# A change to a kernel

A Trainium2 kernel in raw Bass. Each change is traced through the code before it is run; then its result is given, and at the end why.

## The inputs

From the reference program:

~~~python
D_MODEL = 1024
BATCH = 1
SEQ = 256
DEPTH = 1
CHUNK = 64
EPS = 1e-6
MLA_HEADS = D_MODEL // 128
MLA_NOPE = 64
MLA_ROPE = 32
MLA_V = 64
Q_LORA = D_MODEL // 4
KV_LORA = D_MODEL // 8
ROPE_THETA = 10000.0
Q_BLOCK = 128
CA_HEADS = D_MODEL // 128
CA_DIM = 64
CA_LEFT = 8
CA_BAND = (CA_LEFT + 1) * CHUNK
REL_MAX = 256
REL_SIZE = CHUNK + REL_MAX
MIX_WIDTH = MLA_HEADS * MLA_V + CA_HEADS * CA_DIM
IN_WIDTH = Q_LORA + KV_LORA + MLA_ROPE + 3 * CA_HEADS * CA_DIM
N_EXPERTS = 32
TOP_K = 4
D_EXPERT = D_MODEL
SWIGLU_LIMIT = 7.0
SWIGLU_ALPHA = 1.702
ROW_BLOCK = 256
kernel_name = 'hybrid_mla_chunkattn_moe'
_drawn_inputs = setup_inputs
def setup_inputs(seed: int = 0) -> dict:
    key = jax.random.key(seed)
    ks = jax.random.split(key, 24)
    L, D, E, F = DEPTH, D_MODEL, N_EXPERTS, D_EXPERT
    nrm = lambda k, shape, s: jax.random.normal(k, shape, jnp.float32) * s
    gain = lambda k, shape: 1.0 + 0.02 * jax.random.normal(k, shape, jnp.float32)
    return {
        'x': nrm(ks[0], (BATCH, SEQ, D), 1.0),
        'c': nrm(ks[1], (BATCH, D), 1.0),
        'w_ada': nrm(ks[2], (L, D, 6 * D), D ** -0.5),
        'b_ada': nrm(ks[3], (L, 6 * D), 0.02),
        'g_pre_mix': gain(ks[4], (L, D)),
        'g_post_mix': gain(ks[5], (L, D)),
        'g_pre_ffn': gain(ks[6], (L, D)),
        'g_post_ffn': gain(ks[7], (L, D)),
        'w_in': nrm(ks[8], (L, D, IN_WIDTH), D ** -0.5),
        'g_q': gain(ks[9], (L, Q_LORA)),
        'w_qb': nrm(ks[10], (L, Q_LORA, MLA_HEADS * (MLA_NOPE + MLA_ROPE)), Q_LORA ** -0.5),
        'g_kv': gain(ks[11], (L, KV_LORA)),
        'w_kvb': nrm(ks[12], (L, KV_LORA, MLA_HEADS * (MLA_NOPE + MLA_V)), KV_LORA ** -0.5),
        'rel_bias': nrm(ks[13], (L, CA_HEADS, REL_SIZE), 0.5),
        'w_o': nrm(ks[14], (L, MIX_WIDTH, D), MIX_WIDTH ** -0.5),
        'w_router': nrm(ks[15], (L, D, E), D ** -0.5),
        'b_router': nrm(ks[16], (L, E), 0.01),
        'w_gu': nrm(ks[17], (L, E, D, 2 * F), D ** -0.5),
        'b_gu': nrm(ks[18], (L, E, 2 * F), 0.02),
        'w_down': nrm(ks[19], (L, E, F, D), F ** -0.5),
        'b_down': nrm(ks[20], (L, E, D), 0.02),
    }
def setup_inputs(seed=0):
    import zlib
    import numpy as np
    out = dict(_drawn_inputs(seed))
    spreads = {}
    factors = {'g_post_ffn': 6.283, 'g_q': 3.543, 'b_gu': 6.095, 'b_down': 8.0}
    for name, (base, spread) in spreads.items():
        noise = np.random.default_rng([zlib.crc32(name.encode()), seed]).standard_normal(out[name].shape)
        drawn = base * np.exp(spread * noise) if base else spread * noise
        out[name] = __import__('jax').numpy.asarray(drawn.astype(out[name].dtype))
    for name, factor in factors.items():
        out[name] = (out[name] * factor).astype(out[name].dtype)
    return out
~~~

## The kernel

This version passes the check below. Parts that the changes do not touch are left out, as marked.

~~~python
from contextlib import ExitStack
import numpy as np
import concourse.bass as bass
from concourse import mybir
ALU = mybir.AluOpType
ACT = mybir.ActivationFunctionType
AX = mybir.AxisListType
F32 = mybir.dt.float32
BF16 = mybir.dt.bfloat16
I32 = mybir.dt.int32
U32 = mybir.dt.uint32
P = 128
D = 1024
KC = D // P
SEQ = 256
TH = SEQ // P
CHUNK = 64
EPS = 1e-6
HEADS = 8
NOPE, ROPE, VD = 64, 32, 64
QK = NOPE + ROPE
HALF = ROPE // 2
QL, KVL = D // 4, D // 8
ZA = QL + KVL + ROPE
CAW = HEADS * 64
E = 32
F = D
TOPK = 4
LIMIT, ALPHA = 7.0, 1.702
NEG = -1e30
SLOT = 64
MAXBLK = SEQ // SLOT
JOBS = 64
UNIT = 4096
ARENA = 21600
UNITS = 6
RING = 9
TURN = 3
GU_UNITS = 4
SH1, SC1, GT1, SH2, SC2, GT2 = range(6)
GAINED = [SC1, GT1, SC2, GT2]
QW = D // 4
C_ID, C_MASK, C_IOTA, C_TRI, C_ROPE, C_TRIE, C_SEL3, C_J, C_EPS, C_END = np.cumsum(
    [0, P, 2 * P, SEQ, P, 2 * 2 * HALF, E + 1, E, 1, 1]).tolist()
SC_BANK = [0, 1, 6]
GROUPS = []
for mixer in range(2):
# ... lines 48 to 51 left out
def shape_constants():
    c = np.zeros((P, C_END), np.float32)
    p = np.arange(P)
    c[:, C_ID:C_ID + P] = np.eye(P)
    c[:CHUNK, C_MASK + P + CHUNK:C_MASK + 2 * P] = NEG
    c[:, C_IOTA:C_IOTA + SEQ] = np.arange(SEQ)
    c[:, C_TRI:C_TRI + P] = p[:, None] < p[None, :]
    inv = np.float32(10000.0) ** (-np.arange(HALF, dtype=np.float32) / np.float32(HALF))
    ang = np.arange(SEQ, dtype=np.float32)[:, None] * inv[None, :].astype(np.float32)
    for t in range(TH):
# ... lines 62 to 64 left out
    c[:3 * E, C_SEL3:C_SEL3 + E] = np.tile(np.eye(E), (3, 1))
# ... lines 66 to 68 left out
def build(nc, x, c, w_ada, b_ada, g_pre_mix, g_post_mix, g_pre_ffn, g_post_ffn, w_in, g_q, w_qb,
          g_kv, w_kvb, rel_bias, w_o, w_router, b_router, w_gu, b_gu, w_down, b_down, consts, out):
    ctx = ExitStack()
    with ctx:
        def sb(name, shape, dt=F32):
            return ctx.enter_context(nc.sbuf_tensor(name, shape, dt))
        def sem(name):
            return ctx.enter_context(nc.semaphore(name))
# ... lines 77 to 81 left out
        cst = sb("cst", [P, C_END])
# ... lines 83 to 85 left out
        b3 = sb("b3", [3 * E, 2 * F], BF16)
        small = sb("small", [P, 136])
        ident = cst[:, C_ID:C_ID + P]
        iota = cst[:, C_IOTA:C_IOTA + SEQ]
        tri = cst[:, C_TRI:C_TRI + P]
        eps = cst[:, C_EPS:C_EPS + 1]
        at = [0]
        def take(shape, dt=F32, start=None):
            n = int(np.prod(shape[1:]))
            w = n if dt != BF16 else (n + 1) // 2
            s = at[0] if start is None else start
            if start is None:
                at[0] += w
                assert at[0] <= ARENA, at[0]
            v = arena[0:shape[0], s:s + w]
            if dt != F32:
                v = v.bitcast(dt)
            if len(shape) == 3:
                v = v.rearrange("p (a b) -> p a b", a=shape[1])
            if len(shape) == 4:
                v = v.rearrange("p (a b c) -> p a b c", a=shape[1], b=shape[2])
            return v
# ... lines 108 to 139 left out
        bd = mod[0:E, 0:4, :].rearrange("p v n -> p (v n)")
        wr = gain[:, 0, :].rearrange("p (k e) -> p k e", k=KC)
        GT = gain[0:E, 1, :]
        at[0] = (RING - UNITS) * UNIT
        base_hb = at[0]
        hb = take([P, TH, 3, D], BF16)
        bc_gt2 = take([P, D])
        xgT = take([P, KC * SLOT])
        gm = take([P, 512])
        sg = take([P, 512])
        up1 = take([P, 512])
        act_b = take([P, 512])
        actT = take([P, 512])
        y_sb = take([P, 512])
        sel = take([P, TH, SLOT], BF16)
        selG = take([P, TH, 2, SLOT])
        selGT = take([P, SEQ])
        bsel = take([3 * E, SLOT], BF16)
        lg = take([P, TH, E])
        top = take([P, TH, 8])
        topi = take([P, TH, 8], U32)
        topf = take([P, TH, 8])
        gates = take([P, TH, 8])
        M = take([P, TH, E])
        G = take([P, TH, E])
        posm = take([P, TH, E])
        oh = take([P, TH, E])
        brt = take([P, E])
        nbc = take([E, 4])
        jt = take([JOBS, 72])
        tab = take([1, 256], I32)
        out_sb = take([P, TH, D], start=base_hb)
        T_J, T_NB, T_E, T_B = 0, E + 1, 2 * E + 1, 2 * E + 1 + JOBS
        cc, ecc, rcc = small[:, 0:8], small[:, 8:16], small[:, 16:24]
        cols = small[:, 24:40]
# ... lines 175 to 182 left out
        ps = ctx.enter_context(nc.psum_tensor("ps", [P, 8, 512], F32))
        L = {n: sem("in_" + n) for n in (
# ... lines 185 to 188 left out
        S = {n: sem(n) for n in (
# ... lines 190 to 192 left out
            "b3_ok", "sc_ps", "sc_sb", "max_ok", "exp_ok", "pT_ps", "pT_act", "pT_dve", "pv_ps", "o_ok", "oT_ps", "oT_act",
            "oT_dve", "bc_ps", "bc_sb", "wo_ps", "o_rms", "x1_ok", "x1_sq", "x1_rms", "h2_ok", "h2T_ps", "h2T_sb", "hb_ok", "hb_sub", "rows_clear",
            "lg_ps", "g_exp", "gate_ok", "G_ok", "cnt_ps", "nb_ok", "end_ps", "je_ok", "row_ps", "tab_ok", "pos_ok", "GT_ps",
            "GT_sb", "sum_clear", "chain_v", "chain_a", "chain_p",
            "sel_ok", "selG_ok", "gath_ps", "xg_ok", "gate_ps", "up_ok", "comb_ps", "selT_ps", "selT_sb", "gm_ok", "sig_ok", "act_ok",
            "actT_ps", "actT_sb", "y_sb", "f_rms", "res_ok", "stored")}
        arrived = [sem(f"unit_arrived{u}") for u in range(RING)]
        used = [sem(f"unit_used{u}") for u in range(UNITS)]
# ... lines 201 to 207 left out
        def ada_w(u):
            return ring[:, u:u + 2, :].rearrange("p a b -> p (a b)").rearrange("p (j n) -> p j n", j=KC)
# ... lines 210 to 215 left out
        w_om = ring[:, 4:6, :].rearrange("p a b -> p (a b)").rearrange("p (k n) -> p k n", k=KC)
        def place(m, u):
            return (UNITS * m + u) % RING
        def arrival(turn, m, u):
            return 16 * (UNITS * TURN // RING * turn + (UNITS * m + u) // RING + 1)
        def weights(m, u):
            return ring[:, place(m, u), :].rearrange("p (k n) -> p k n", k=2 if u < GU_UNITS else 4)
        def load(sp, e, m, u):
            if u < GU_UNITS:
                src = gu_v[bass.ds(e, 1), :, 2 * u:2 * u + 2, :]
            else:
                src = dn_v[bass.ds(e, 1), :, 4 * (u - GU_UNITS):4 * (u - GU_UNITS) + 4, :]
            sp.dma_start(weights(m, u), src.rearrange("a p k n -> p (a k) n")).then_inc(arrived[place(m, u)], 16)
        block = ctx.enter_context(nc.Block())
        @block.sync
        def _(sp):
            def ada(v):
                for half in (slice(0, KC // 2), slice(KC // 2, KC)):
                    sp.dma_start(ada_w(ada_at[v])[:, half, :],
                                 ada_v[:, half, v * D:(v + 1) * D]).then_inc(L[ada_in[v]][half.start // 4], 16)
# ... lines 236 to 288 left out
            def follow(e, m):
                jobs_done = sp.value_load(tab[0:1, bass.ds(T_J + 1 + e, 1)], min_val=1, max_val=JOBS)
                for u in range(UNITS):
                    ahead, nu = divmod(u + RING, UNITS)
                    if isinstance(e, int) and e + ahead >= E:
                        break
                    sp.wait_ge(used[u], jobs_done)
                    load(sp, e + ahead, (m + ahead) % TURN, nu)
# ... lines 297 to 305 left out
        def _(pool):
            chain = [0]
            def link(ins):
                chain[0] += 1
                ins.then_inc(S["chain_p"], 1)
                pool.wait_ge(S["chain_p"], chain[0])
            link(nc.gpsimd.memset(mod[:, :, :], 0.0))
            link(nc.gpsimd.memset(gain[:, :, :], 0.0))
            nc.gpsimd.memset(small[:, 131:132], 0.0).then_inc(S["rows_clear"], 1)
            pool.wait_ge(S["rows_clear"], 1)
            link(nc.gpsimd.memset(bias[0:CHUNK, :, 0:CHUNK], NEG))
            nc.gpsimd.memset(ones, 1.0).then_inc(S["ones_ok"], 1)
            pool.wait_ge(S["ones_ok"], 1)
            pool.wait_ge(L["bgu"], 48)
            r = b_gu_f
            link(nc.gpsimd.tensor_copy(b3[:, :], r))
            for first in (E, 2 * E):
                for i in range(first // E, 3):
                    rows = slice(i * E, (i + 1) * E)
                    link(nc.gpsimd.tensor_tensor(r[rows, :], r[rows, :], b3[rows, :], ALU.subtract))
                    link(nc.gpsimd.tensor_copy(b3[rows, :], r[rows, :]))
            nc.gpsimd.memset(small[:, 129:130], 0.0).then_inc(S["b3_ok"], 1)
            pool.wait_ge(S["mod_ok"], 6)
            pool.dma_start(wr, w_router[0].rearrange("(k p) n -> p k n", p=P)).then_inc(L["wr"], 16)
            pool.dma_start(brt, b_router.partition_broadcast(P)[:, 0, :]).then_inc(L["wr"], 16)
            pool.wait_ge(S["bc_ps"], 4)
            pool.dma_start(bd, b_down[0]).then_inc(L["bd"], 16)
            for t in range(TH):
                for i in range(2):
                    pool.wait_ge(S["hb_ok"], 3 * t + i + 1)
                    if i == 0:
                        pool.wait_ge(S["h2T_ps"], t + 1)
                    nc.gpsimd.tensor_tensor(h2[:, t, :], h2[:, t, :], hb[:, t, i, :],
                                            ALU.subtract).then_inc(S["hb_sub"], 1)
        @block.tensor
        def _(pe):
            mm = nc.tensor.matmul
            def transposes(blocks, dst):
                for i, (src, m) in enumerate(blocks):
                    last = nc.tensor.transpose(dst[0:m, i * P:(i + 1) * P], src, ident)
                return last
            def ada(v, bank, col, rows=range(KC)):
                w = ada_w(ada_at[v])
                for j in rows:
                    if j % 4 == 0 or j == rows[0]:
                        pe.wait_ge(L[ada_in[v]][j // 4], 16)
                    for g in range(4):
                        last = mm(ps[32 * g:32 * g + 32, bank, col:col + QW], silu_c[:, j, :],
                                  w[:, j, g * QW:(g + 1) * QW], start=(j == 0), stop=(j == KC - 1))
                if rows[-1] == KC - 1:
                    last.then_inc(S["ada_ps"], 1)
            def spread(v, bank):
                for g in range(4):
                    last = mm(ps[:, bank + g // 2, (g % 2) * QW:(g % 2 + 1) * QW],
                              ident[:, 32 * g:32 * g + 1].to_broadcast([P, P]), mod[:, v, :],
                              start=True, stop=True)
                last.then_inc(S["bc_ps"], 1)
# ... lines 363 to 440 left out
            def scores(i):
                mixer, b, heads = GROUPS[i]
                K = (b + 1) * P
# ... lines 444 to 456 left out
            def transposed(i):
                pe.wait_ge(S["exp_ok"], i + 1)
                if i >= 2:
                    pe.wait_ge(S["pT_act" if i % 2 == 0 else "pT_dve"], i // 2)
                transposes([(p_sb[:, i % 3, j * P:(j + 1) * P], P) for j in range(4)],
                           ps[:, 2 + i % 2, :]).then_inc(S["pT_ps"], 1)
# ... lines 463 to 524 left out
            mm(ps[:, 1, 2 * E:3 * E], ones.to_broadcast([P, P]), M[:, 0, :], start=False,
               stop=True).then_inc(S["cnt_ps"], 1)
            for t in range(TH):
                last = nc.tensor.transpose(ps[0:E, 2, t * P:(t + 1) * P], G[:, t, :], ident)
            last.then_inc(S["GT_ps"], 1)
            pe.wait_ge(S["nb_ok"], 1)
            nb = nbc[:, 0:1]
            trie = cst[0:E, C_TRIE:C_TRIE + E + 1]
            mm(ps[0:JOBS, 3, 0:E], nb.to_broadcast([E, JOBS]), trie[:, 1:E + 1], start=True, stop=True)
            mm(ps[0:JOBS, 3, E:2 * E], nb.to_broadcast([E, JOBS]), ident[0:E, 0:E], start=True,
               stop=True).then_inc(S["end_ps"], 1)
            pe.wait_ge(S["je_ok"], 1)
            mm(ps[0:1, 4, T_J:T_J + E + 1], nb, trie, start=True, stop=True)
            mm(ps[0:1, 4, T_NB:T_NB + E], nb, ident[0:E, 0:E], start=True, stop=True)
            mm(ps[0:1, 4, T_E:T_E + JOBS], jt[:, 64:65], ident[0:JOBS, 0:JOBS], start=True, stop=True)
            mm(ps[0:1, 4, T_B:T_B + JOBS], jt[:, 65:66], ident[0:JOBS, 0:JOBS], start=True,
               stop=True).then_inc(S["row_ps"], 1)
            GATE, UP, Y, TR = 4, 5, 6, 7
            def gather():
                for k in range(KC):
                    n = 0
                    for t in range(TH):
                        for i in range(3):
                            last = mm(ps[:, GATE, k * SLOT:(k + 1) * SLOT], hb[:, t, i, k * P:(k + 1) * P],
                                      sel[:, t, :], start=(n == 0), stop=(n == 5))
                            n += 1
                last.then_inc(S["gath_ps"], 1)
            def combine(done=None):
                for t in range(TH):
                    for n in range(2):
                        last = mm(ps[:, 2 * t + n, :], selGT[64 * n:64 * n + 64, t * P:(t + 1) * P],
                                  y_sb[64 * n:64 * n + 64, :], start=False, stop=True, skip_group_check=True)
                    if done is not None:
                        last.then_inc(done, 1)
            pe.wait_ge(S["hb_ok"], 3 * TH)
            pe.wait_ge(S["b3_ok"], 1)
            pe.wait_ge(S["tab_ok"], 1)
            pe.wait_ge(S["sel_ok"], 1)
            gather()
            def bias_down():
                pe.wait_ge(S["GT_sb"], 1)
                pe.wait_ge(L["bd"], 16)
                for t in range(TH):
                    for n in range(2):
                        mm(ps[:, 2 * t + n, :], GT[:, t * P:(t + 1) * P], bd[:, n * 512:(n + 1) * 512],
                           start=False, stop=True, skip_group_check=True)
            def expert(turn, m):
                e = turn * TURN + m
                blocks = pe.value_load(tab[0:1, bass.ds(T_NB + e, 1)], min_val=1, max_val=MAXBLK)
                before = pe.value_load(tab[0:1, bass.ds(T_J + e, 1)], min_val=0, max_val=JOBS)
                with pe.Fori(0, blocks) as blk:
                    job = pe.snap(before + blk)
                    pe.wait_ge(S["xg_ok"], job + 1)
                    for bank in range(2):
                        for g in range(2):
                            mm(ps[64 * g:64 * g + 64, GATE + bank, :], bsel,
                               b3[:, bank * F + 512 * g:bank * F + 512 * g + 512], start=True, stop=False)
                    for u in range(GU_UNITS):
                        pe.wait_ge(arrived[place(m, u)], arrival(turn, m, u))
                        last_unit = u == GU_UNITS - 1
                        seq = ([(bank, k) for bank in range(2) for k in range(2)] if last_unit else
                               [(bank, k) for k in range(2) for bank in range(2)])
                        for bank, k in seq:
                            kk = 2 * u + k
                            for g in range(2):
                                last = mm(ps[64 * g:64 * g + 64, GATE + bank, :], xgT[:, kk * SLOT:(kk + 1) * SLOT],
                                          weights(m, u)[:, k, bank * F + 512 * g:bank * F + 512 * g + 512],
                                          start=False, stop=(kk == KC - 1))
                            if last_unit and (bank, k) == (0, 1):
                                last.then_inc(S["gate_ps"], 1)
                        last.then_inc(used[u], 1)
                    pe.wait_ge(S["y_sb"], job + 1)
                    pe.wait_ge(S["sum_clear"], 1)
                    pe.wait_ge(S["selT_sb"], job + 1)
                    combine()
                    pe.wait_ge(S["selG_ok"], job + 1)
                    for t in range(TH):
                        last = nc.tensor.transpose(ps[:, Y, t * P:(t + 1) * P],
                                                   selG[:, t, :, :].rearrange("p a s -> p (a s)"), ident)
                    last.then_inc(S["selT_ps"], 1)
                    pe.wait_ge(S["act_ok"], job + 1)
                    transposes([(act_b[:, j * P:(j + 1) * P], P) for j in range(4)],
                               ps[:, TR, :]).then_inc(S["actT_ps"], 1)
                    pe.wait_ge(S["sel_ok"], job + 2)
                    gather()
                    pe.wait_ge(S["actT_sb"], job + 1)
                    pe.wait_ge(S["selT_sb"], job + 2)
                    for d in range(2):
                        pe.wait_ge(arrived[place(m, GU_UNITS + d)], arrival(turn, m, GU_UNITS + d))
                        for j in range(4):
                            for n in range(2):
                                last = mm(ps[64 * n:64 * n + 64, Y, :], actT[:, j * P + 64 * d:j * P + 64 * d + 64],
                                          weights(m, GU_UNITS + d)[:, j, 512 * n:512 * n + 512],
                                          start=(d == 0 and j == 0), stop=(d == 1 and j == 3))
                        last.then_inc(used[GU_UNITS + d], 1)
            with pe.Fori(0, E // TURN) as turn:
                for m in range(TURN):
                    expert(turn, m)
            for m in range(E % TURN):
                expert(E // TURN, m)
                if m == 0:
                    bias_down()
            total = pe.value_load(tab[0:1, T_J + E:T_J + E + 1], min_val=E, max_val=JOBS)
            pe.wait_ge(S["y_sb"], total + 1)
            combine(S["comb_ps"])
        @block.scalar
        def _(act):
            a = nc.scalar.activation
            chain = [0]
            def link(ins):
                chain[0] += 1
                ins.then_inc(S["chain_a"], 1)
                act.wait_ge(S["chain_a"], chain[0])
            act.dma_start(gq_col, g_q[0].rearrange("(k p) -> p k", p=P)).then_inc(L["gcol"], 16)
            act.dma_start(gkv_col, g_kv[0].rearrange("(k p) -> p k", p=P)).then_inc(L["gcol"], 16)
# ... lines 640 to 642 left out
            for t in range(TH):
                link(a(xn[:, t, :], xs[:, t, :], ACT.Square, accum_out=ssq[:, t:t + 1]))
            act.wait_ge(L["cst"], 16)
            a(rms[:, 0:2], ssq[:, 0:2], ACT.Sqrt, bias=eps, scale=1.0 / D).then_inc(S["x_rms"], 1)
            act.wait_ge(S["col_ok"], 1)
# ... lines 648 to 691 left out
            def exps(i):
                mixer, b, heads = GROUPS[i]
                K = (b + 1) * P
                act.wait_ge(S["max_ok"], i + 1)
                if i >= 3:
                    act.wait_ge(S["pT_ps"], i - 2)
                for n, h in enumerate(heads):
                    r = (2 * mixer + b) * HEADS + h
                    last = a(p_sb[:, i % 3, n * K:(n + 1) * K], s_sb[:, i % 3, n * K:(n + 1) * K], ACT.Exp,
                             bias=nmax[:, 4 * (i % 3) + n:4 * (i % 3) + n + 1], accum_out=rsum[:, r:r + 1])
                last.then_inc(S["exp_ok"], 1)
# ... lines 703 to 715 left out
            def row(i):
                act.wait_ge(S["bc_ps"], i + 1)
                b, dst = 2 * (i % 2), bc[i] if i < 3 else bc_gt2
                nc.scalar.copy(dst.rearrange("p (n c) -> p n c", n=2), ps[:, b:b + 2, :]).then_inc(S["bc_sb"], 1)
# ... lines 720 to 771 left out
        def _(dve):
            v = nc.vector
            chain = [0]
            def link(ins):
                chain[0] += 1
                ins.then_inc(S["chain_v"], 1)
                dve.wait_ge(S["chain_v"], chain[0])
# ... lines 779 to 788 left out
            def mod_row(i, vec, bank, col):
                dve.wait_ge(S["ada_ps"], i + 1)
                if i == 0:
                    dve.wait_ge(L["bada"], 16)
                    dve.wait_ge(L["gain"], 64)
                first = v.tensor_tensor(mod[:, vec, :], ps[:, bank, col:col + QW], mod[:, vec, :], ALU.add)
                if vec in GAINED:
                    link(first)
                    plus = 1.0 if vec in (SC1, SC2) else 0.0
                    first = v.scalar_tensor_tensor(mod[:, vec, :], mod[:, vec, :], plus,
                                                   gain[:, GAINED.index(vec), :], ALU.add, ALU.mult)
                first.then_inc(S["mod_ok"], 1)
# ... lines 801 to 820 left out
            def rotate(x1, x2, shape, t, tmp):
                cs = cst[:, C_ROPE + 2 * HALF * t:C_ROPE + 2 * HALF * t + HALF]
                sn = cst[:, C_ROPE + 2 * HALF * t + HALF:C_ROPE + 2 * HALF * (t + 1)]
                if len(shape) == 3:
                    cs, sn = cs.unsqueeze(1).to_broadcast(shape), sn.unsqueeze(1).to_broadcast(shape)
                v.tensor_tensor(tmp[0], x1, cs, ALU.mult)
                v.tensor_tensor(tmp[1], x2, sn, ALU.mult)
                v.tensor_tensor(tmp[2], x2, cs, ALU.mult)
                link(v.tensor_tensor(tmp[3], x1, sn, ALU.mult))
                v.tensor_tensor(x1, tmp[0], tmp[1], ALU.subtract)
                return v.tensor_tensor(x2, tmp[2], tmp[3], ALU.add)
# ... lines 832 to 905 left out
            for t in range(TH):
# ... lines 907 to 916 left out
                link(v.scalar_tensor_tensor(h2[:, t, :], xs[:, t, :], rstd[:, 2 + t:3 + t], bc[2],
                                            ALU.mult, ALU.mult))
                v.tensor_tensor(h2[:, t, :], h2[:, t, :], bc[1], ALU.add).then_inc(S["h2_ok"], 1)
            dve.wait_ge(S["lg_ps"], 1)
            dve.wait_ge(L["wr"], 32)
# ... lines 922 to 925 left out
            link(last)
            v.tensor_scalar(nb_neg, top[:, :, 0], -1.0, None, ALU.mult).then_inc(S["gate_ok"], 1)
            for t in range(TH):
                last = v.max_index(topi[:, t, :], top[:, t, :], lg[:, t, :])
# ... lines 930 to 947 left out
                        link(last)
            last.then_inc(S["G_ok"], 1)
            dve.wait_ge(S["cnt_ps"], 1)
            cnt = ps[0:E, 1, 0:1]
            for i in range(1, MAXBLK):
                last = v.tensor_scalar(nbc[:, i:i + 1], cnt, float(SLOT * i), None, ALU.is_gt)
            link(last)
            link(v.tensor_tensor(nbc[:, 1:2], nbc[:, 1:2], nbc[:, 2:3], ALU.add))
            v.scalar_tensor_tensor(nbc[:, 0:1], nbc[:, 1:2], 1.0, nbc[:, 3:4], ALU.add, ALU.add).then_inc(S["nb_ok"], 1)
            link(v.scalar_tensor_tensor(posm, ps[:, 1, E:3 * E].rearrange("p (t e) -> p t e", t=TH), 1.0, M,
                                        ALU.add, ALU.mult))
            v.tensor_scalar(posm, posm, -1.0, None, ALU.add).then_inc(S["pos_ok"], 1)
            dve.wait_ge(S["GT_ps"], 1)
            v.tensor_copy(GT, ps[0:E, 2, 0:SEQ]).then_inc(S["GT_sb"], 1)
            dve.wait_ge(S["end_ps"], 1)
            link(v.tensor_scalar(jt[:, 0:E], ps[0:JOBS, 3, 0:E], cst[0:JOBS, C_J:C_J + 1], None, ALU.is_le))
            link(v.tensor_tensor(jt[:, E:2 * E], jt[:, 0:E], ps[0:JOBS, 3, E:2 * E], ALU.mult))
            link(v.tensor_reduce(jt[:, 64:66], jt[:, 0:2 * E].rearrange("p (a e) -> p a e", a=2), AX.X, ALU.add))
            v.tensor_scalar(jt[:, 64:65], jt[:, 64:65], float(E - 1), None, ALU.min)
            link(v.tensor_tensor(jt[:, 65:66], cst[0:JOBS, C_J:C_J + 1], jt[:, 65:66], ALU.subtract))
            v.tensor_scalar(jt[:, 65:66], jt[:, 65:66], float(MAXBLK - 1), float(SLOT), ALU.min,
                            ALU.mult).then_inc(S["je_ok"], 1)
            dve.wait_ge(S["row_ps"], 1)
            v.tensor_copy(tab[:, 0:T_B + JOBS], ps[0:1, 4, 0:T_B + JOBS]).then_inc(S["tab_ok"], 1)
            dve.wait_ge(S["tab_ok"], 1)
            dve.wait_ge(S["pos_ok"], 1)
            def expert_and_slots(job):
                ex = dve.value_load(tab[0:1, bass.ds(T_E + job, 1)], min_val=0, max_val=E - 1)
                first = dve.value_load(tab[0:1, bass.ds(T_B + job, 1)], min_val=0, max_val=SEQ - SLOT)
                return ex, cst[:, bass.ds(C_IOTA + first, SLOT)]
            def select_tokens(ex, slots):
                v.tensor_copy(bsel, cst[0:3 * E, bass.ds(C_SEL3 + ex, 1)].to_broadcast([3 * E, SLOT]))
                for t in range(TH):
                    last = v.tensor_scalar(sel[:, t, :], slots, posm[:, t, bass.ds(ex, 1)], None, ALU.is_equal)
                last.then_inc(S["sel_ok"], 1)
            def select_gates(ex, slots):
                for t in range(TH):
                    last = v.tensor_scalar(selG[:, t, :, :], slots.unsqueeze(1).to_broadcast([P, 2, SLOT]),
                                           posm[:, t, bass.ds(ex, 1)], G[:, t, bass.ds(ex, 1)], ALU.is_equal, ALU.mult)
                last.then_inc(S["selG_ok"], 1)
            ex, slots = expert_and_slots(0)
            select_tokens(ex, slots)
            select_gates(ex, slots)
            v.memset(y_sb, 0.0).then_inc(S["y_sb"], 1)
            v.memset(selGT, 0.0).then_inc(S["selT_sb"], 1)
            v.memset(ps[:, 0:4, :], 0.0).then_inc(S["sum_clear"], 1)
            total = dve.value_load(tab[0:1, T_J + E:T_J + E + 1], min_val=E, max_val=JOBS)
            with dve.Fori(0, total) as job:
                ex, slots = expert_and_slots(job + 1)
                dve.wait_ge(S["gate_ps"], job + 1)
                v.tensor_scalar(gm, ps[:, 4, :], LIMIT, None, ALU.min).then_inc(S["gm_ok"], 1)
                select_tokens(ex, slots)
                dve.wait_ge(S["sig_ok"], job + 1)
                v.tensor_tensor(gm, gm, sg, ALU.mult)
                dve.wait_ge(used[GU_UNITS - 1], job + 1)
                v.tensor_scalar(up1, ps[:, 5, :], LIMIT, -LIMIT, ALU.min, ALU.max).then_inc(S["up_ok"], 1)
                dve.wait_ge(S["up_ok"], job + 1)
                v.scalar_tensor_tensor(act_b, up1, 1.0, gm, ALU.add, ALU.mult).then_inc(S["act_ok"], 1)
                dve.wait_ge(S["actT_ps"], job + 1)
                v.tensor_copy(actT, ps[:, 7, :]).then_inc(S["actT_sb"], 1)
                select_gates(ex, slots)
            for t in range(TH):
                dve.wait_ge(S["f_rms"], t + 1)
                link(v.reciprocal(rstd[:, t:t + 1], rms[:, t:t + 1]))
                link(v.scalar_tensor_tensor(out_sb[:, t, :].rearrange("p (n c) -> p n c", n=2),
                                            ps[:, 2 * t:2 * t + 2, :], rstd[:, t:t + 1],
                                            bc_gt2.rearrange("p (n c) -> p n c", n=2), ALU.mult, ALU.mult))
                v.tensor_tensor(out_sb[:, t, :], out_sb[:, t, :], xs[:, t, :], ALU.add).then_inc(S["res_ok"], 1)
_INS = ['x', 'c', 'w_ada', 'b_ada', 'g_pre_mix', 'g_post_mix', 'g_pre_ffn', 'g_post_ffn', 'w_in', 'g_q', 'w_qb',
        'g_kv', 'w_kvb', 'rel_bias', 'w_o', 'w_router', 'b_router', 'w_gu', 'b_gu', 'w_down', 'b_down']
_OUTS = [((1, SEQ, D), 'float32')]
def kernel(**inputs):
# ... lines 1020 to 1025 left out
    for name in _INS + ['consts']:
        a = shape_constants() if name == 'consts' else _np.ascontiguousarray(inputs[name])
        arrays[f"in_{name}_dram"] = a
        args.append(nc.dram_tensor(f"in_{name}_dram", a.shape, _mybir.dt.from_np(a.dtype), kind="ExternalInput").ap())
    for i, (shape, dtype) in enumerate(_OUTS):
        dt = _mybir.dt.from_np(_np.dtype(dtype))
        args.append(nc.dram_tensor(f"out_{i}_dram", shape, dt, kind="ExternalOutput").ap())
# ... lines 1033 to 1037 left out
~~~

## The check

Each version is built for the chip and then run in the instruction-level simulator with its race detector on. The run must end, and the outputs must be finite and agree with the reference within bounds. A version can fail by a data race, a semaphore race, a deadlock, NaN or inf, wrong values, a read of memory that it has not written, or a refusal by the build. The simulator fills memory that was never written with NaN and refuses most reads of bytes that still belong to an earlier tile. The race detector takes semaphore waits and drains, with what follows from them, as order. Queue order serves between TensorE's matmuls and transposes, except in the row-tile case below; on another engine it does not order a compute instruction's write after an earlier compute instruction's read, whatever the distance. It also counts as data races, when nothing orders them, two engines on one PSUM bank and 32-partition quadrant, reads included; two matmuls from different row tiles of one tiling mode into one bank and quadrant; and two Pool instructions in which different Q7 cores both read or both write the same 16 partitions, the cores being counted from each operand's start partition. A wait on an engine's compute instruction covers its earlier compute instructions. Most reads of SBUF or PSUM bytes last written under another tensor's name are refused, padding included.

## Change 1, to the kernel above

~~~diff
--- before.py
+++ after.py
@@ -29,10 +29,11 @@
 LIMIT, ALPHA = 7.0, 1.702
 NEG = -1e30
 SLOT = 64
+FEW = SLOT // 2
 MAXBLK = SEQ // SLOT
 JOBS = 64
 UNIT = 4096
-ARENA = 21600
+ARENA = 21300
 UNITS = 6
 RING = 9
 TURN = 3
@@ -40,8 +41,8 @@
 SH1, SC1, GT1, SH2, SC2, GT2 = range(6)
 GAINED = [SC1, GT1, SC2, GT2]
 QW = D // 4
-C_ID, C_MASK, C_IOTA, C_TRI, C_ROPE, C_TRIE, C_SEL3, C_J, C_EPS, C_END = np.cumsum(
-    [0, P, 2 * P, SEQ, P, 2 * 2 * HALF, E + 1, E, 1, 1]).tolist()
+C_ID, C_MASK, C_IOTA, C_FEW, C_TRI, C_ROPE, C_TRIE, C_SEL3, C_J, C_EPS, C_END = np.cumsum(
+    [0, P, 2 * P, SEQ, SEQ, P, 2 * 2 * HALF, E + 1, E, 1, 1]).tolist()
 SC_BANK = [0, 1, 6]
 GROUPS = []
 for mixer in range(2):
@@ -55,6 +56,7 @@
     c[:, C_ID:C_ID + P] = np.eye(P)
     c[:CHUNK, C_MASK + P + CHUNK:C_MASK + 2 * P] = NEG
     c[:, C_IOTA:C_IOTA + SEQ] = np.arange(SEQ)
+    c[:, C_FEW:C_FEW + SEQ] = np.arange(SEQ) // SLOT * SLOT + np.arange(SEQ) % FEW
     c[:, C_TRI:C_TRI + P] = p[:, None] < p[None, :]
     inv = np.float32(10000.0) ** (-np.arange(HALF, dtype=np.float32) / np.float32(HALF))
     ang = np.arange(SEQ, dtype=np.float32)[:, None] * inv[None, :].astype(np.float32)
@@ -147,6 +149,7 @@
         xgT = take([P, KC * SLOT])
         gm = take([P, 512])
         sg = take([P, 512])
+        base_up = at[0]
         up1 = take([P, 512])
         act_b = take([P, 512])
         actT = take([P, 512])
@@ -155,20 +158,22 @@
         selG = take([P, TH, 2, SLOT])
         selGT = take([P, SEQ])
         bsel = take([3 * E, SLOT], BF16)
+        M = take([P, TH, E])
+        G = take([P, TH, E])
+        posm = take([P, TH, E])
+        brt = take([P, E])
+        tab = take([1, 256], I32)
+        out_sb = take([P, TH, D], start=base_hb)
+        at[0] = base_up
         lg = take([P, TH, E])
         top = take([P, TH, 8])
         topi = take([P, TH, 8], U32)
         topf = take([P, TH, 8])
         gates = take([P, TH, 8])
-        M = take([P, TH, E])
-        G = take([P, TH, E])
-        posm = take([P, TH, E])
         oh = take([P, TH, E])
-        brt = take([P, E])
-        nbc = take([E, 4])
-        jt = take([JOBS, 72])
-        tab = take([1, 256], I32)
-        out_sb = take([P, TH, D], start=base_hb)
+        nbc = take([E, 14])
+        jt = take([JOBS, 3 * E + 6])
+        assert at[0] <= base_up + 512
         T_J, T_NB, T_E, T_B = 0, E + 1, 2 * E + 1, 2 * E + 1 + JOBS
         cc, ecc, rcc = small[:, 0:8], small[:, 8:16], small[:, 16:24]
         cols = small[:, 24:40]
@@ -193,7 +198,7 @@
             "b3_ok", "sc_ps", "sc_sb", "max_ok", "exp_ok", "pT_ps", "pT_act", "pT_dve", "pv_ps", "o_ok", "oT_ps", "oT_act",
             "oT_dve", "bc_ps", "bc_sb", "wo_ps", "o_rms", "x1_ok", "x1_sq", "x1_rms", "h2_ok", "h2T_ps", "h2T_sb", "hb_ok", "hb_sub", "rows_clear",
             "lg_ps", "g_exp", "gate_ok", "G_ok", "cnt_ps", "nb_ok", "end_ps", "je_ok", "row_ps", "tab_ok", "pos_ok", "GT_ps",
-            "GT_sb", "sum_clear", "chain_v", "chain_a", "chain_p",
+            "GT_sb", "sum_half", "chain_v", "chain_a", "chain_p",
             "sel_ok", "selG_ok", "gath_ps", "xg_ok", "gate_ps", "up_ok", "comb_ps", "selT_ps", "selT_sb", "gm_ok", "sig_ok", "act_ok",
             "actT_ps", "actT_sb", "y_sb", "f_rms", "res_ok", "stored")}
         arrived = [sem(f"unit_arrived{u}") for u in range(RING)]
@@ -528,17 +533,26 @@
                 last = nc.tensor.transpose(ps[0:E, 2, t * P:(t + 1) * P], G[:, t, :], ident)
             last.then_inc(S["GT_ps"], 1)
             pe.wait_ge(S["nb_ok"], 1)
-            nb = nbc[:, 0:1]
+            nb, few_neg = nbc[:, 8:9], nbc[:, 10:11]
             trie = cst[0:E, C_TRIE:C_TRIE + E + 1]
             mm(ps[0:JOBS, 3, 0:E], nb.to_broadcast([E, JOBS]), trie[:, 1:E + 1], start=True, stop=True)
-            mm(ps[0:JOBS, 3, E:2 * E], nb.to_broadcast([E, JOBS]), ident[0:E, 0:E], start=True,
+            mm(ps[0:JOBS, 3, E:2 * E], nb.to_broadcast([E, JOBS]), ident[0:E, 0:E], start=True, stop=True)
+            mm(ps[0:JOBS, 3, 2 * E:3 * E], nb.to_broadcast([E, JOBS]), trie[:, 1:E + 1], start=True, stop=False)
+            mm(ps[0:JOBS, 3, 2 * E:3 * E], few_neg.to_broadcast([E, JOBS]), ident[0:E, 0:E], start=False,
                stop=True).then_inc(S["end_ps"], 1)
             pe.wait_ge(S["je_ok"], 1)
             mm(ps[0:1, 4, T_J:T_J + E + 1], nb, trie, start=True, stop=True)
             mm(ps[0:1, 4, T_NB:T_NB + E], nb, ident[0:E, 0:E], start=True, stop=True)
-            mm(ps[0:1, 4, T_E:T_E + JOBS], jt[:, 64:65], ident[0:JOBS, 0:JOBS], start=True, stop=True)
-            mm(ps[0:1, 4, T_B:T_B + JOBS], jt[:, 65:66], ident[0:JOBS, 0:JOBS], start=True,
+            mm(ps[0:1, 4, T_E:T_E + JOBS], jt[:, 3 * E:3 * E + 1], ident[0:JOBS, 0:JOBS], start=True, stop=True)
+            mm(ps[0:1, 4, T_B:T_B + JOBS], jt[:, 3 * E + 4:3 * E + 5], ident[0:JOBS, 0:JOBS], start=True,
                stop=True).then_inc(S["row_ps"], 1)
+            pe.wait_ge(S["pos_ok"], 1)
+            pe.wait_ge(S["GT_sb"], 1)
+            pe.wait_ge(L["bd"], 16)
+            for t in range(TH):
+                for n in range(2):
+                    mm(ps[:, 2 * t + n, :], GT[:, t * P:(t + 1) * P], bd[:, n * 512:(n + 1) * 512],
+                       start=True, stop=True)
             GATE, UP, Y, TR = 4, 5, 6, 7
             def gather():
                 for k in range(KC):
@@ -549,84 +563,99 @@
                                       sel[:, t, :], start=(n == 0), stop=(n == 5))
                             n += 1
                 last.then_inc(S["gath_ps"], 1)
-            def combine(done=None):
-                for t in range(TH):
-                    for n in range(2):
-                        last = mm(ps[:, 2 * t + n, :], selGT[64 * n:64 * n + 64, t * P:(t + 1) * P],
-                                  y_sb[64 * n:64 * n + 64, :], start=False, stop=True, skip_group_check=True)
-                    if done is not None:
-                        last.then_inc(done, 1)
+            def combine(job, parts, done=None):
+                slots, width = P // parts, D // parts
+                for turn in range(parts // 2):
+                    if turn:
+                        pe.wait_ge(S["sum_half"], job + 1)
+                    for t in range(TH):
+                        for half in range(2):
+                            n = parts // 2 * half + turn
+                            on = slice(slots * n, slots * n + slots)
+                            last = mm(ps[:, 2 * t + half, width * turn:width * turn + width],
+                                      selGT[on, t * P:(t + 1) * P], y_sb[on, 0:width], start=False, stop=True,
+                                      skip_group_check=True)
+                        if done is not None and turn == parts // 2 - 1:
+                            last.then_inc(done, 1)
+                    if turn == 0 and (parts > 2 or done is None):
+                        last.then_inc(S["sum_half"], 1)
+            def slots_column(job):
+                return pe.value_load(tab[0:1, bass.ds(T_B + job, 1)], min_val=0, max_val=2 * SEQ - SLOT)
+            def combine_before(job, done=None):
+                with pe.If(slots_column(job - 1) >= SEQ):
+                    combine(job, 4, done)
+                with pe.Else():
+                    combine(job, 2, done)
             pe.wait_ge(S["hb_ok"], 3 * TH)
             pe.wait_ge(S["b3_ok"], 1)
             pe.wait_ge(S["tab_ok"], 1)
             pe.wait_ge(S["sel_ok"], 1)
             gather()
-            def bias_down():
-                pe.wait_ge(S["GT_sb"], 1)
-                pe.wait_ge(L["bd"], 16)
+            def work(turn, m, job, parts):
+                slots, width = P // parts, F // parts
+                pe.wait_ge(S["xg_ok"], job + 1)
+                for bank in range(2):
+                    for g in range(parts):
+                        mm(ps[slots * g:slots * g + slots, GATE + bank, 0:width], bsel[:, 0:slots],
+                           b3[:, bank * F + width * g:bank * F + width * g + width], start=True, stop=False)
+                for u in range(GU_UNITS):
+                    pe.wait_ge(arrived[place(m, u)], arrival(turn, m, u))
+                    last_unit = u == GU_UNITS - 1
+                    seq = ([(bank, k) for bank in range(2) for k in range(2)] if last_unit else
+                           [(bank, k) for k in range(2) for bank in range(2)])
+                    for bank, k in seq:
+                        kk = 2 * u + k
+                        for g in range(parts):
+                            last = mm(ps[slots * g:slots * g + slots, GATE + bank, 0:width],
+                                      xgT[:, kk * SLOT:kk * SLOT + slots],
+                                      weights(m, u)[:, k, bank * F + width * g:bank * F + width * g + width],
+                                      start=False, stop=(kk == KC - 1))
+                        if last_unit and (bank, k) == (0, 1):
+                            last.then_inc(S["gate_ps"], 1)
+                    last.then_inc(used[u], 1)
+                pe.wait_ge(S["y_sb"], job + 1)
+                pe.wait_ge(S["selT_sb"], job + 1)
+                combine_before(job)
+                pe.wait_ge(S["selG_ok"], job + 1)
                 for t in range(TH):
-                    for n in range(2):
-                        mm(ps[:, 2 * t + n, :], GT[:, t * P:(t + 1) * P], bd[:, n * 512:(n + 1) * 512],
-                           start=False, stop=True, skip_group_check=True)
+                    last = nc.tensor.transpose(ps[:, Y, t * P:(t + 1) * P],
+                                               selG[:, t, :, :].rearrange("p a s -> p (a s)"), ident)
+                last.then_inc(S["selT_ps"], 1)
+                pe.wait_ge(S["act_ok"], job + 1)
+                transposes([(act_b[:, j * P:(j + 1) * P], P) for j in range(width // P)],
+                           ps[:, TR, :]).then_inc(S["actT_ps"], 1)
+                pe.wait_ge(S["sel_ok"], job + 2)
+                gather()
+                pe.wait_ge(S["actT_sb"], job + 1)
+                pe.wait_ge(S["selT_sb"], job + 2)
+                for d in range(2):
+                    pe.wait_ge(arrived[place(m, GU_UNITS + d)], arrival(turn, m, GU_UNITS + d))
+                    for k in range(4):
+                        g, j = divmod(4 * d + k, width // P)
+                        for n in range(parts):
+                            last = mm(ps[slots * n:slots * n + slots, Y, 0:width],
+                                      actT[:, j * P + slots * g:j * P + slots * g + slots],
+                                      weights(m, GU_UNITS + d)[:, k, width * n:width * n + width],
+                                      start=(d == 0 and k == 0), stop=(d == 1 and k == 3))
+                    last.then_inc(used[GU_UNITS + d], 1)
             def expert(turn, m):
                 e = turn * TURN + m
                 blocks = pe.value_load(tab[0:1, bass.ds(T_NB + e, 1)], min_val=1, max_val=MAXBLK)
                 before = pe.value_load(tab[0:1, bass.ds(T_J + e, 1)], min_val=0, max_val=JOBS)
                 with pe.Fori(0, blocks) as blk:
                     job = pe.snap(before + blk)
-                    pe.wait_ge(S["xg_ok"], job + 1)
-                    for bank in range(2):
-                        for g in range(2):
-                            mm(ps[64 * g:64 * g + 64, GATE + bank, :], bsel,
-                               b3[:, bank * F + 512 * g:bank * F + 512 * g + 512], start=True, stop=False)
-                    for u in range(GU_UNITS):
-                        pe.wait_ge(arrived[place(m, u)], arrival(turn, m, u))
-                        last_unit = u == GU_UNITS - 1
-                        seq = ([(bank, k) for bank in range(2) for k in range(2)] if last_unit else
-                               [(bank, k) for k in range(2) for bank in range(2)])
-                        for bank, k in seq:
-                            kk = 2 * u + k
-                            for g in range(2):
-                                last = mm(ps[64 * g:64 * g + 64, GATE + bank, :], xgT[:, kk * SLOT:(kk + 1) * SLOT],
-                                          weights(m, u)[:, k, bank * F + 512 * g:bank * F + 512 * g + 512],
-                                          start=False, stop=(kk == KC - 1))
-                            if last_unit and (bank, k) == (0, 1):
-                                last.then_inc(S["gate_ps"], 1)
-                        last.then_inc(used[u], 1)
-                    pe.wait_ge(S["y_sb"], job + 1)
-                    pe.wait_ge(S["sum_clear"], 1)
-                    pe.wait_ge(S["selT_sb"], job + 1)
-                    combine()
-                    pe.wait_ge(S["selG_ok"], job + 1)
-                    for t in range(TH):
-                        last = nc.tensor.transpose(ps[:, Y, t * P:(t + 1) * P],
-                                                   selG[:, t, :, :].rearrange("p a s -> p (a s)"), ident)
-                    last.then_inc(S["selT_ps"], 1)
-                    pe.wait_ge(S["act_ok"], job + 1)
-                    transposes([(act_b[:, j * P:(j + 1) * P], P) for j in range(4)],
-                               ps[:, TR, :]).then_inc(S["actT_ps"], 1)
-                    pe.wait_ge(S["sel_ok"], job + 2)
-                    gather()
-                    pe.wait_ge(S["actT_sb"], job + 1)
-                    pe.wait_ge(S["selT_sb"], job + 2)
-                    for d in range(2):
-                        pe.wait_ge(arrived[place(m, GU_UNITS + d)], arrival(turn, m, GU_UNITS + d))
-                        for j in range(4):
-                            for n in range(2):
-                                last = mm(ps[64 * n:64 * n + 64, Y, :], actT[:, j * P + 64 * d:j * P + 64 * d + 64],
-                                          weights(m, GU_UNITS + d)[:, j, 512 * n:512 * n + 512],
-                                          start=(d == 0 and j == 0), stop=(d == 1 and j == 3))
-                        last.then_inc(used[GU_UNITS + d], 1)
+                    with pe.If(slots_column(job) >= SEQ):
+                        work(turn, m, job, 4)
+                    with pe.Else():
+                        work(turn, m, job, 2)
             with pe.Fori(0, E // TURN) as turn:
                 for m in range(TURN):
                     expert(turn, m)
             for m in range(E % TURN):
                 expert(E // TURN, m)
-                if m == 0:
-                    bias_down()
             total = pe.value_load(tab[0:1, T_J + E:T_J + E + 1], min_val=E, max_val=JOBS)
             pe.wait_ge(S["y_sb"], total + 1)
-            combine(S["comb_ps"])
+            combine_before(total, S["comb_ps"])
         @block.scalar
         def _(act):
             a = nc.scalar.activation
@@ -948,32 +977,36 @@
                         link(last)
             last.then_inc(S["G_ok"], 1)
             dve.wait_ge(S["cnt_ps"], 1)
-            cnt = ps[0:E, 1, 0:1]
-            for i in range(1, MAXBLK):
-                last = v.tensor_scalar(nbc[:, i:i + 1], cnt, float(SLOT * i), None, ALU.is_gt)
-            link(last)
-            link(v.tensor_tensor(nbc[:, 1:2], nbc[:, 1:2], nbc[:, 2:3], ALU.add))
-            v.scalar_tensor_tensor(nbc[:, 0:1], nbc[:, 1:2], 1.0, nbc[:, 3:4], ALU.add, ALU.add).then_inc(S["nb_ok"], 1)
+            link(v.tensor_copy(nbc[:, 12:13], ps[0:E, 1, 0:1]))
+            link(v.tensor_scalar(nbc[:, 0:8], iota[0:E, 0:SEQ:FEW], nbc[:, 12:13], None, ALU.is_lt))
+            link(v.tensor_reduce(nbc[:, 8:10], nbc[:, 0:8].rearrange("p (b a) -> p a b", a=2), AX.X, ALU.add))
+            link(v.tensor_scalar(nbc[:, 8:9], nbc[:, 8:9], 1.0, None, ALU.max))
+            v.tensor_tensor(nbc[:, 10:11], nbc[:, 9:10], nbc[:, 8:9], ALU.subtract).then_inc(S["nb_ok"], 1)
             link(v.scalar_tensor_tensor(posm, ps[:, 1, E:3 * E].rearrange("p (t e) -> p t e", t=TH), 1.0, M,
                                         ALU.add, ALU.mult))
             v.tensor_scalar(posm, posm, -1.0, None, ALU.add).then_inc(S["pos_ok"], 1)
             dve.wait_ge(S["GT_ps"], 1)
             v.tensor_copy(GT, ps[0:E, 2, 0:SEQ]).then_inc(S["GT_sb"], 1)
             dve.wait_ge(S["end_ps"], 1)
-            link(v.tensor_scalar(jt[:, 0:E], ps[0:JOBS, 3, 0:E], cst[0:JOBS, C_J:C_J + 1], None, ALU.is_le))
+            j_col = cst[0:JOBS, C_J:C_J + 1]
+            j_ex, j_blk, j_few, j_out = (jt[:, 3 * E + i:3 * E + i + 1] for i in (0, 1, 2, 4))
+            v.tensor_scalar(jt[:, 2 * E:3 * E], ps[0:JOBS, 3, 2 * E:3 * E], j_col, None, ALU.is_le)
+            link(v.tensor_scalar(jt[:, 0:E], ps[0:JOBS, 3, 0:E], j_col, None, ALU.is_le))
             link(v.tensor_tensor(jt[:, E:2 * E], jt[:, 0:E], ps[0:JOBS, 3, E:2 * E], ALU.mult))
-            link(v.tensor_reduce(jt[:, 64:66], jt[:, 0:2 * E].rearrange("p (a e) -> p a e", a=2), AX.X, ALU.add))
-            v.tensor_scalar(jt[:, 64:65], jt[:, 64:65], float(E - 1), None, ALU.min)
-            link(v.tensor_tensor(jt[:, 65:66], cst[0:JOBS, C_J:C_J + 1], jt[:, 65:66], ALU.subtract))
-            v.tensor_scalar(jt[:, 65:66], jt[:, 65:66], float(MAXBLK - 1), float(SLOT), ALU.min,
-                            ALU.mult).then_inc(S["je_ok"], 1)
+            link(v.tensor_reduce(jt[:, 3 * E:3 * E + 3], jt[:, 0:3 * E].rearrange("p (a e) -> p a e", a=3), AX.X,
+                                 ALU.add))
+            v.tensor_tensor(j_few, j_few, j_ex, ALU.subtract)
+            link(v.tensor_tensor(j_blk, j_col, j_blk, ALU.subtract))
+            v.tensor_scalar(j_ex, j_ex, float(E - 1), None, ALU.min)
+            link(v.tensor_scalar(j_blk, j_blk, float(MAXBLK - 1), float(SLOT), ALU.min, ALU.mult))
+            v.scalar_tensor_tensor(j_out, j_few, float(SEQ), j_blk, ALU.mult, ALU.add).then_inc(S["je_ok"], 1)
             dve.wait_ge(S["row_ps"], 1)
             v.tensor_copy(tab[:, 0:T_B + JOBS], ps[0:1, 4, 0:T_B + JOBS]).then_inc(S["tab_ok"], 1)
             dve.wait_ge(S["tab_ok"], 1)
             dve.wait_ge(S["pos_ok"], 1)
             def expert_and_slots(job):
                 ex = dve.value_load(tab[0:1, bass.ds(T_E + job, 1)], min_val=0, max_val=E - 1)
-                first = dve.value_load(tab[0:1, bass.ds(T_B + job, 1)], min_val=0, max_val=SEQ - SLOT)
+                first = dve.value_load(tab[0:1, bass.ds(T_B + job, 1)], min_val=0, max_val=2 * SEQ - SLOT)
                 return ex, cst[:, bass.ds(C_IOTA + first, SLOT)]
             def select_tokens(ex, slots):
                 v.tensor_copy(bsel, cst[0:3 * E, bass.ds(C_SEL3 + ex, 1)].to_broadcast([3 * E, SLOT]))
@@ -990,7 +1023,6 @@
             select_gates(ex, slots)
             v.memset(y_sb, 0.0).then_inc(S["y_sb"], 1)
             v.memset(selGT, 0.0).then_inc(S["selT_sb"], 1)
-            v.memset(ps[:, 0:4, :], 0.0).then_inc(S["sum_clear"], 1)
             total = dve.value_load(tab[0:1, T_J + E:T_J + E + 1], min_val=E, max_val=JOBS)
             with dve.Fori(0, total) as job:
                 ex, slots = expert_and_slots(job + 1)
~~~

### Trace

1. Hunks in order.
- `FEW = 32`; `ARENA` 21600 to 21300.
- New constant block `C_FEW` (256 columns) directly after `C_IOTA`, holding `i//64*64 + i%32`.
- Arena: `lg, top, topi, topf, gates, oh, nbc [E,14], jt [JOBS,102]` move onto the words of `up1`; `M, G, posm, brt, tab` move up.
- Semaphore `sum_clear` replaced by `sum_half`.
- TensorE: third column group in bank 3; `T_E`/`T_B` rows from `jt[:,96]`, `jt[:,100]`; `bias_down` moved ahead with `start=True` into banks 0-3.
- `combine(job, parts)`, `slots_column`, `combine_before` (reads `tab[T_B + job - 1]`), `work(..., parts)` under `pe.If/Else`.
- VectorE: new `nbc`/`jt` arithmetic, `max_val` of `first` raised to 448, PSUM memset removed.

2. Space. Start 3×4096 = 12288; hb 3072, bc_gt2 1024, seven 512 tiles 3584, giving 19968; sel 64, selG 256, selGT 256, bsel 32, giving 20576; M, G, posm 192, brt 32, tab 256, giving 21056 ≤ 21300 words. Overlay: 64+4×16+64+14+102 = 308 ≤ 512. `cst` grows 1024 bytes per partition, the arena shrinks 1200. The earlier takes (lines 108-139) are left out.

3. Overlay on `up1`. All views belong to the one arena tensor, so no name changes. `up1` is first written in job 0 after `dve.wait_ge(used[3], 1)`. TensorE's reads of `nbc` and `jt` precede those matmuls, and a wait covers earlier instructions. VectorE's own reads precede `tab_ok`, which it waits on. The routing lines 930-947 are left out.

4. Table. For cnt = 20: thresholds 0,32,…,224 with `is_lt` give [1,0,…]; evens sum 1 in column 8, odds 0 in column 9; nb = 1, `few_neg` = -1. For cnt = 70: [1,1,1,0…], nb = 2, odds 1, `few_neg` = -1 (last block 6 tokens). For cnt = 40: nb 1, `few_neg` 0. For cnt = 0: nb = max(0,1) = 1, few. `j_few` = #(end_e − few_e ≤ j) − #(end_e ≤ j), which is 1 only on the last block of a few expert. `j_out` = 256·few + 64·blk ≤ 448. `C_IOTA + 256 + 64b` lands in `C_FEW`, giving 32 slots twice; with the broadcast in `selG` that is four copies, matching `on` slices of 32. The unlinked `j_ex` read (subtract) is covered by the next `link` before `min` writes it; that write is covered before `je_ok`.

5. Accumulation in bank 3: the third matmul has `start=True`, the fourth adds on the same 64 partitions and columns; earlier columns keep data. Sound.

6. Early `bias_down`. Banks 1, 2, 3 are read by VectorE: `cnt`/`posm` (closed by `pos_ok`), `GT` (by `GT_sb`), `jt` (by `je_ok`, waited earlier). Bank 0 (logits) is read before `pos_ok` on VectorE. `start=True` over all 128 partitions and 512 columns sets every bit, so the later `start=False` combines add; the removed memset is not needed. `L["bd"]` depends on `bc_ps ≥ 4`, raised earlier on TensorE: no cycle.

7. `combine_before(0)` reads `tab[T_B − 1]` = `T_E + 63`, written by the `tab_ok` copy, value min(·,31) = 31 < 256, so parts = 2. `y_sb` and `selGT` are zero from the memsets. In bounds and written.

8. `sum_half` count. Every in-loop combine increments once (parts 2 with `done is None`, or parts 4), so after combine(j) turn 0 the value is j+1, and `wait_ge(sum_half, job + 1)` is met by exactly that increment. Final combine: parts 4 increments to total+1 and waits for it; parts 2 does neither. One `then_inc` per instruction in each case. No deadlock, no ambiguous wait.

9. Row tiles inside one combine, parts = 4. n = 2·half + turn. Turn 0: rows 0-31 into banks 0, 2 and rows 64-95 into banks 1, 3. Turn 1: rows 32-63 into banks 0, 2 and rows 96-127 into banks 1, 3. The Trainium skill, "PSUM — Partial Sum Buffer", states that two row tiles of one tiling mode writing one bank and quadrant collide. Turn 0 before turn 1 is closed by the `sum_half` wait.

10. Row tiles across combines. Turn 1 of combine(j) (rows 32-63, bank 0) against turn 0 of combine(j+1) (rows 0-31, bank 0), when jobs j−1 and j are both few. Is there order? combine(j+1) follows `wait_ge(y_sb, j+2)`; `y_sb` is raised after the Y matmuls of job j (`used[5]`), which were issued after combine(j), and a wait on an engine's compute instruction covers its earlier compute instructions. Likewise `selT_sb ≥ j+2` follows `selT_ps`, issued after combine(j). The ScalarE lines that raise these are left out; the waits on TensorE are printed. Closed on those waits.

11. Stale halves in few jobs. GATE bank: `gather` writes all 512 columns, the job overwrites 0:256, so 256:512 hold finite gathered values; `gm`, `sg` are finite. UP bank 5 columns 256:512, TR bank 7 columns 256:512 and Y bank 6 columns 256:512 are read whole by VectorE/ScalarE. If job 0 is few, are they written? The printed TensorE lines show banks 0, 1, 6 for scores, 2-3 for transposes; writes to banks 5 and 7 before the expert loop are in left-out lines 363-440 and 463-524, so the printed lines do not settle it. Those columns never reach a matmul: `act_b` is read for j < 2, `actT` columns below 256, `y_sb[on, 0:256]`.

12. Layout, parts = 4. `start=True` per g clears only quadrant g of its bank; column tiles at 32g are legal. Features 256g + c sit in `act_b[32g+slot, c]`; transposed block j gives feature 256g+128j+p at `actT[:, 128j+32g+slot]`; chunk 4d+k = 2g+j matches `divmod(4d+k, 2)`. For parts = 2, divmod by 4 gives g = d, j = k, as before. Output columns: n = 2·half+turn covers 512·half+256·turn, matching bank and column. `xgT` uses slots 0:32 of each chunk. Both branches raise the same semaphores the same number of times.

13. Legality. Operands at partition 96 with K = 32 fit the tile positions 0/32/64/96 given in the Trainium skill, "TensorE: Matmul & The Clock Gate"; `selGT` and `y_sb` start on the same partition. `If` nested in `If` inside two `Fori` uses more registers; the Trainium skill does not say what limit applies.

14. Weighing. No certain fault follows. The possible ones: an unwritten half of bank 5 or 7 read in a first few job, and register or nesting refusal. The riskiest new access is the four-row-tile combine into banks 0-3, closed by `pe.wait_ge(S["sum_half"], job + 1)` and by the `y_sb`/`selT_sb` waits. The forecast is a pass.

Verdict before the run: it passes the check (chance of passing: 62 in 100).

### Result

The version passed the check.

## Why change 1 passed

A near version failed with a data race:

~~~text
PsumBankConflict: PSUM bank conflict (core 0): PE WRITE(ps) and the earlier PE WRITE(ps) both use PSUM bank 0, partitions 0-31, and nothing orders them: the earlier instruction is PE instruction #890 and engine PE is only synchronized with PE instructions through #817. PSUM collision: two Tensor Engine matmuls from different row tiles (stationary operands at SBUF partitions 0 and 32, tiling mode 32x128) write the same PSUM bank quadrant (partitions 0-127 and 0-127) without ordering. The PE array runs different row tiles of one tiling mode concurrently; on trn2 this is NRT error 1004 (PSUM_COLLISION) at 4 or more fp32 columns per matmul and silently wrong sums at 1-2 columns.
[cut]
~~~

From that version to this one (the hunks that bear on the fault; 5 others are left out):

~~~diff
--- before.py
+++ after.py
@@ -199,5 +199,5 @@
             "oT_dve", "bc_ps", "bc_sb", "wo_ps", "o_rms", "x1_ok", "x1_sq", "x1_rms", "h2_ok", "h2T_ps", "h2T_sb", "hb_ok", "hb_sub", "rows_clear",
             "lg_ps", "g_exp", "gate_ok", "G_ok", "cnt_ps", "nb_ok", "end_ps", "je_ok", "row_ps", "tab_ok", "pos_ok", "GT_ps",
-            "GT_sb", "sum_clear", "chain_v", "chain_a", "chain_p",
+            "GT_sb", "sum_half", "chain_v", "chain_a", "chain_p",
             "sel_ok", "selG_ok", "gath_ps", "xg_ok", "gate_ps", "up_ok", "comb_ps", "selT_ps", "selT_sb", "gm_ok", "sig_ok", "act_ok",
             "actT_ps", "actT_sb", "y_sb", "f_rms", "res_ok", "stored")}
@@ -557,21 +564,27 @@
                             n += 1
                 last.then_inc(S["gath_ps"], 1)
-            def combine(parts, done=None):
+            def combine(job, parts, done=None):
                 slots, width = P // parts, D // parts
-                for t in range(TH):
-                    for n in range(parts):
-                        on = slice(slots * n, slots * n + slots)
-                        last = mm(ps[:, 2 * t + width * n // 512, width * n % 512:width * n % 512 + width],
-                                  selGT[on, t * P:(t + 1) * P], y_sb[on, 0:width], start=False, stop=True,
-                                  skip_group_check=True)
-                    if done is not None:
-                        last.then_inc(done, 1)
+                for turn in range(parts // 2):
+                    if turn:
+                        pe.wait_ge(S["sum_half"], job + 1)
+                    for t in range(TH):
+                        for half in range(2):
+                            n = parts // 2 * half + turn
+                            on = slice(slots * n, slots * n + slots)
+                            last = mm(ps[:, 2 * t + half, width * turn:width * turn + width],
+                                      selGT[on, t * P:(t + 1) * P], y_sb[on, 0:width], start=False, stop=True,
+                                      skip_group_check=True)
+                        if done is not None and turn == parts // 2 - 1:
+                            last.then_inc(done, 1)
+                    if turn == 0 and (parts > 2 or done is None):
+                        last.then_inc(S["sum_half"], 1)
             def slots_column(job):
                 return pe.value_load(tab[0:1, bass.ds(T_B + job, 1)], min_val=0, max_val=2 * SEQ - SLOT)
             def combine_before(job, done=None):
                 with pe.If(slots_column(job - 1) >= SEQ):
-                    combine(4, done)
+                    combine(job, 4, done)
                 with pe.Else():
-                    combine(2, done)
+                    combine(job, 2, done)
             pe.wait_ge(S["hb_ok"], 3 * TH)
             pe.wait_ge(S["b3_ok"], 1)
~~~

The riskiest place is `combine` with `parts = 4`. There `on` gives four 32-row tiles at SBUF partitions 0, 32, 64 and 96. The rule stands in the message and in the Trainium skill, "PSUM — Partial Sum Buffer": different row tiles of one tiling mode may not write one bank and quadrant without order, and queue order does not supply it.

The near version looped `for n in range(parts)` into bank `2 * t + width * n // 512`. With `width` 256 and t = 0, n = 0 and n = 1 both wrote bank 0, back to back. That matches the message: bank 0, stationary operands at partitions 0 and 32, mode 32x128. The pair #890 and its successor is likely these two matmuls.

The passing version uses `n = parts // 2 * half + turn`. Turn 0 puts tile 0 into banks 0 and 2 and tile 64 into banks 1 and 3. Tiles 32 and 96 follow only after `pe.wait_ge(S["sum_half"], job + 1)`, met by the increment on the last matmul of turn 0. Each earlier combine adds one, so the value is exact. With `parts = 2`, as in the original kernel, each row tile has its own banks and needs no wait. Chip behaviour: not run.

The trace in hindsight. The forecast was right. Steps 8 and 9 decided it: they mapped the four row tiles to banks and closed turn 0 against turn 1 with the `sum_half` wait, the line the near version lacks. Step 10 rested on left-out ScalarE lines for what raises `y_sb` and `selT_sb`; steps 2, 3, 6 (bank 0) and 11 also leaned on left-out lines. The result settles, for the simulator and these inputs, the doubt of step 11 about unwritten halves of banks 5 and 7, and the doubt of step 13 about nested `pe.If` at build.

To carry over. When a change cuts a matmul's stationary operand into more row tiles, list the start partition and PSUM bank of each matmul. Two different row tiles of one tiling mode that write one bank and quadrant need a wait or an explicit drain between them, with a wait's count checked on every branch.
